# Expert phase of the MoE: the row layout of the weight halves with matching transposes, the width of the accumulating matmuls, and the place of the POOL drain

A Trainium2 kernel in Tile, reviewed for correctness before it was run.

## The reference

~~~python
import math
import jax, jax.numpy as jnp
from jax import lax
import numpy as np
D_MODEL = 1024
BATCH = 1
SEQ = 1024
DEPTH = 1
HG_HEADS = 4
HG_DK = 128
HG_DV = 128
HG_WIDTH = HG_HEADS * HG_DK
HG_CHUNK = 64
DA_HEADS = 4
DA_HEAD = 64
DA_VDIM = 2 * DA_HEAD
DA_QK_WIDTH = DA_HEADS * 2 * DA_HEAD
DA_WIDTH = DA_HEADS * DA_VDIM
Q_BLOCK = 128
ROPE_THETA = 10000.0
N_GROUPS = 4
EXPERTS_PER_GROUP = 8
N_EXPERTS = N_GROUPS * EXPERTS_PER_GROUP
TOP_K = 2
D_FF_EXPERT = 512
MOE_BLOCK = 128
EPS = 1e-6
IN_COLS = 4 * HG_WIDTH + 2 * DA_QK_WIDTH + DA_WIDTH + 2 * D_MODEL
kernel_name = "hybrid_hgrn2_diffattn_hiermoe"
def rms_norm(x, gain):
    xf = x.astype(jnp.float32)
    y = xf * lax.rsqrt(jnp.mean(xf * xf, axis=-1, keepdims=True) + EPS)
    return (y * gain.astype(jnp.float32)).astype(x.dtype)
def rope(x, pos):
    half = x.shape[-1] // 2
    inv = ROPE_THETA ** (-jnp.arange(half, dtype=jnp.float32) / half)
    ang = pos.astype(jnp.float32)[:, None] * inv[None, :]
    cos = jnp.cos(ang)[None, :, None, :]
    sin = jnp.sin(ang)[None, :, None, :]
    x1, x2 = x[..., :half].astype(jnp.float32), x[..., half:].astype(jnp.float32)
    return jnp.concatenate([x1 * cos - x2 * sin, x1 * sin + x2 * cos], axis=-1).astype(x.dtype)
def hgrn2_chunked(q, k, v, log_f):
    B, S, H, DK = q.shape
    DV = v.shape[-1]
    C = HG_CHUNK
    NC = S // C
    def to_chunks(t):
        return t.astype(jnp.float32).reshape(B, NC, C, H, t.shape[-1]).transpose(1, 0, 3, 2, 4)
    qc, kc, vc, gc = to_chunks(q), to_chunks(k), to_chunks(v), to_chunks(log_f)
    causal = jnp.tril(jnp.ones((C, C), dtype=bool))
    def step(state, inp):
        qi, ki, vi, gi = inp
        b = jnp.cumsum(gi, axis=-2)
        b_ref = b[..., C // 2 - 1:C // 2, :]
        q_rel = qi * jnp.exp(b - b_ref)
        k_rel = ki * jnp.exp(b_ref - b)
        scores = jnp.einsum('bhtk,bhsk->bhts', q_rel, k_rel)
        scores = jnp.where(causal, scores, 0.0)
        o = (jnp.einsum('bhts,bhsv->bhtv', scores, vi)
             + jnp.einsum('bhtk,bhkv->bhtv', qi * jnp.exp(b), state))
        b_end = b[..., -1:, :]
        k_end = ki * jnp.exp(b_end - b)
        new_state = (jnp.exp(b_end[..., 0, :])[..., None] * state
                     + jnp.einsum('bhsk,bhsv->bhkv', k_end, vi))
        return new_state, o
    state0 = jnp.zeros((B, H, DK, DV), jnp.float32)
    _, o = lax.scan(step, state0, (qc, kc, vc, gc))
    return o.transpose(1, 0, 3, 2, 4).reshape(B, S, H, DV)
def diff_attention(q1, q2, k1, k2, v, lam):
    B, S, H, D = q1.shape
    NQ = S // Q_BLOCK
    scale = D ** -0.5
    key_pos = jnp.arange(S)
    def block(i):
        start = i * Q_BLOCK
        qb1 = lax.dynamic_slice_in_dim(q1, start, Q_BLOCK, axis=1)
        qb2 = lax.dynamic_slice_in_dim(q2, start, Q_BLOCK, axis=1)
        qpos = start + jnp.arange(Q_BLOCK)
        mask = key_pos[None, :] <= qpos[:, None]
        def probs(qb, kk):
            s = jnp.einsum('bqhd,bshd->bhqs', qb, kk).astype(jnp.float32) * scale
            return jax.nn.softmax(jnp.where(mask, s, -jnp.inf), axis=-1)
        a = probs(qb1, k1) - lam * probs(qb2, k2)
        return jnp.einsum('bhqs,bshv->bqhv', a.astype(v.dtype), v)
    o = lax.map(block, jnp.arange(NQ))
    return o.transpose(1, 0, 2, 3, 4).reshape(B, S, H, v.shape[-1])
def hier_moe(xn, w_rg, b_rg, w_re, b_re, w1, w3, w2):
    B, S, D = xn.shape
    T = B * S
    xt = xn.reshape(T, D)
    g_logits = (xt @ w_rg).astype(jnp.float32) + b_rg.astype(jnp.float32)
    g_sel = jnp.argmax(g_logits, axis=-1)
    g_w = jnp.max(jax.nn.softmax(g_logits, axis=-1), axis=-1, keepdims=True)
    e_logits = ((xt @ w_re).astype(jnp.float32) + b_re.astype(jnp.float32)).reshape(
        T, N_GROUPS, EXPERTS_PER_GROUP)
    e_in_group = jnp.sum(e_logits * jax.nn.one_hot(g_sel, N_GROUPS, dtype=jnp.float32)[:, :, None], axis=1)
    top_v, top_i = lax.top_k(e_in_group, TOP_K)
    e_w = jax.nn.softmax(top_v, axis=-1) * g_w
    A = T * TOP_K
    expert_id = (g_sel[:, None] * EXPERTS_PER_GROUP + top_i).reshape(A).astype(jnp.int32)
    token_id = jnp.repeat(jnp.arange(T, dtype=jnp.int32), TOP_K)
    weight = e_w.reshape(A)
    order = jnp.argsort(expert_id)
    se = expert_id[order]
    counts = jnp.zeros((N_EXPERTS,), jnp.int32).at[expert_id].add(1)
    padded = (counts + MOE_BLOCK - 1) // MOE_BLOCK * MOE_BLOCK
    pad_end = jnp.cumsum(padded)
    pad_start = pad_end - padded
    start = jnp.cumsum(counts) - counts
    dest = pad_start[se] + jnp.arange(A, dtype=jnp.int32) - start[se]
    P = A + N_EXPERTS * MOE_BLOCK
    NB = P // MOE_BLOCK
    buf_tok = jnp.full((P,), T, jnp.int32).at[dest].set(token_id[order])
    buf_w = jnp.zeros((P,), jnp.float32).at[dest].set(weight[order])
    block_start = jnp.arange(NB, dtype=jnp.int32) * MOE_BLOCK
    block_expert = jnp.minimum(
        jnp.sum(pad_end[None, :] <= block_start[:, None], axis=1), N_EXPERTS - 1).astype(jnp.int32)
    x_pad = jnp.concatenate([xt, jnp.zeros((1, D), xt.dtype)], axis=0)
    def run_block(args):
        tok, w, e = args
        xb = x_pad[tok]
        hid = jax.nn.silu(xb @ w1[e]) * (xb @ w3[e])
        return (hid @ w2[e]) * w[:, None].astype(xb.dtype)
    y = lax.map(run_block, (buf_tok.reshape(NB, MOE_BLOCK), buf_w.reshape(NB, MOE_BLOCK), block_expert))
    out = jnp.zeros((T + 1, D), xt.dtype).at[buf_tok].add(y.reshape(P, D))
    return out[:T].reshape(B, S, D)
def setup_inputs(seed: int = 0) -> dict:
    key = jax.random.key(seed)
    ks = jax.random.split(key, 20)
    def nrm(k, shape, scale):
        return jax.random.normal(k, shape, jnp.float32) * scale
    def gain(k, shape):
        return 1.0 + nrm(k, shape, 0.02)
    return {
        "x": nrm(ks[0], (BATCH, SEQ, D_MODEL), 1.0),
        "norm_mix": gain(ks[1], (DEPTH, D_MODEL)),
        "w_in": nrm(ks[2], (DEPTH, D_MODEL, IN_COLS), D_MODEL ** -0.5),
        "hg_lb": nrm(ks[3], (DEPTH + 1, HG_WIDTH), 0.1),
        "hg_out_norm": gain(ks[4], (DEPTH, HG_DV)),
        "da_q_norm": gain(ks[5], (DEPTH, DA_HEAD)),
        "da_k_norm": gain(ks[6], (DEPTH, DA_HEAD)),
        "da_lambda": nrm(ks[7], (DEPTH, 4, DA_HEAD), 0.1),
        "da_out_norm": gain(ks[8], (DEPTH, DA_VDIM)),
        "w_branch_hg": nrm(ks[9], (DEPTH, HG_WIDTH, D_MODEL), HG_WIDTH ** -0.5),
        "w_branch_da": nrm(ks[10], (DEPTH, DA_WIDTH, D_MODEL), DA_WIDTH ** -0.5),
        "w_out": nrm(ks[11], (DEPTH, D_MODEL, D_MODEL), D_MODEL ** -0.5),
        "norm_moe": gain(ks[12], (DEPTH, D_MODEL)),
        "w_router_group": nrm(ks[13], (DEPTH, D_MODEL, N_GROUPS), D_MODEL ** -0.5),
        "b_router_group": nrm(ks[14], (DEPTH, N_GROUPS), 0.01),
        "w_router_expert": nrm(ks[15], (DEPTH, D_MODEL, N_EXPERTS), D_MODEL ** -0.5),
        "b_router_expert": nrm(ks[16], (DEPTH, N_EXPERTS), 0.01),
        "w1": nrm(ks[17], (DEPTH, N_EXPERTS, D_MODEL, D_FF_EXPERT), D_MODEL ** -0.5),
        "w3": nrm(ks[18], (DEPTH, N_EXPERTS, D_MODEL, D_FF_EXPERT), D_MODEL ** -0.5),
        "w2": nrm(ks[19], (DEPTH, N_EXPERTS, D_FF_EXPERT, D_MODEL), D_FF_EXPERT ** -0.5),
    }
def reference(x, norm_mix, w_in, hg_lb, hg_out_norm, da_q_norm, da_k_norm, da_lambda,
              da_out_norm, w_branch_hg, w_branch_da, w_out, norm_moe, w_router_group,
              b_router_group, w_router_expert, b_router_expert, w1, w3, w2):
    B, S, _ = x.shape
    pos = jnp.arange(S)
    widths = [HG_WIDTH] * 4 + [DA_QK_WIDTH, DA_QK_WIDTH, DA_WIDTH, D_MODEL, D_MODEL]
    splits = [int(v) for v in np.cumsum(widths)[:-1]]
    lb_all = jnp.cumsum(jax.nn.softmax(hg_lb.astype(jnp.float32), axis=0), axis=0)
    for l in range(DEPTH):
        h = rms_norm(x, norm_mix[l])
        proj = h @ w_in[l]
        hq, hf, hi, hog, dq, dk, dv, gate_hg, gate_da = jnp.split(proj, splits, axis=-1)
        lb = lb_all[l]
        f = lb + (1.0 - lb) * jax.nn.sigmoid(hf.astype(jnp.float32))
        heads_hg = lambda t: t.reshape(B, S, HG_HEADS, t.shape[-1] // HG_HEADS)
        o_hg = hgrn2_chunked(heads_hg(hq), heads_hg(1.0 - f), heads_hg(hi), heads_hg(jnp.log(f)))
        o_hg = rms_norm(o_hg, hg_out_norm[l]) * jax.nn.silu(heads_hg(hog).astype(jnp.float32))
        y_hg = o_hg.reshape(B, S, HG_WIDTH).astype(x.dtype) @ w_branch_hg[l]
        qn = rope(rms_norm(dq.reshape(B, S, 2 * DA_HEADS, DA_HEAD), da_q_norm[l]), pos)
        kn = rope(rms_norm(dk.reshape(B, S, 2 * DA_HEADS, DA_HEAD), da_k_norm[l]), pos)
        qn = qn.reshape(B, S, DA_HEADS, 2, DA_HEAD)
        kn = kn.reshape(B, S, DA_HEADS, 2, DA_HEAD)
        v = dv.reshape(B, S, DA_HEADS, DA_VDIM)
        lam_p = da_lambda[l].astype(jnp.float32)
        lam_init = 0.8 - 0.6 * math.exp(-0.3 * l)
        lam = jnp.exp(jnp.sum(lam_p[0] * lam_p[1])) - jnp.exp(jnp.sum(lam_p[2] * lam_p[3])) + lam_init
        o_da = diff_attention(qn[..., 0, :], qn[..., 1, :], kn[..., 0, :], kn[..., 1, :], v, lam)
        o_da = rms_norm(o_da, da_out_norm[l]) * (1.0 - lam_init)
        y_da = o_da.reshape(B, S, DA_WIDTH).astype(x.dtype) @ w_branch_da[l]
        mixed = jax.nn.sigmoid(gate_hg) * y_hg + jax.nn.sigmoid(gate_da) * y_da
        x = x + (mixed @ w_out[l]).astype(x.dtype)
        x = x + hier_moe(rms_norm(x, norm_moe[l]), w_router_group[l], b_router_group[l],
                         w_router_expert[l], b_router_expert[l], w1[l], w3[l], w2[l]).astype(x.dtype)
    return x
_drawn_inputs = setup_inputs
def setup_inputs(seed=0):
    import zlib
    import numpy as np
    out = dict(_drawn_inputs(seed))
    spreads = {}
    factors = {'hg_out_norm': 16.346,
     'da_q_norm': 2.914,
     'da_k_norm': 2.943,
     'b_router_group': 10.884,
     'b_router_expert': 23.804,
     'da_out_norm': 13.068,
     'norm_moe': 4.297}
    for name, (base, spread) in spreads.items():
        noise = np.random.default_rng([zlib.crc32(name.encode()), seed]).standard_normal(out[name].shape)
        drawn = base * np.exp(spread * noise) if base else spread * noise
        out[name] = __import__('jax').numpy.asarray(drawn.astype(out[name].dtype))
    for name, factor in factors.items():
        out[name] = (out[name] * factor).astype(out[name].dtype)
    return out
~~~

## The kernel before

This version passed the check below.

Parts that the change does not touch are left out, as marked.

~~~python
import itertools
import math
from contextlib import ExitStack
import numpy as np
import concourse.bass as bass
import concourse.tile as tile
from concourse import mybir
from concourse import bacc as _bacc
from concourse._compat import with_exitstack
from concourse.bass_utils import run_bass_kernel_spmd as _run
F32 = mybir.dt.float32
F32R = mybir.dt.float32r
BF = mybir.dt.bfloat16
I32 = mybir.dt.int32
AF = mybir.ActivationFunctionType
OP = mybir.AluOpType
AX = mybir.AxisListType
PSUM = bass.MemoryType.PSUM
S = 1024
D = 1024
NT = S // 128
KB = D // 128
H = 4
HG = 512
NG = 4
EG = 8
NE = 32
FF = 512
EPS = 1e-6
FAR = 2048
C = 96
AHEAD = 2
DEEP = 4
FIRST_LOADS = 9
HELD = 15
LEAD = 3
EXTRA = 2
AGAIN = 3
LATE = 2
WAIT = mybir.DependencyInfo(mybir.DependencyClass.Sync, mybir.DependencyReason.DATA)
AFTER = mybir.DependencyInfo(mybir.DependencyClass.NoSync, mybir.DependencyReason.DATA)
PRIO = 4000
SCHED = {"0": [1, 0, 1, 99],
# ... lines 44 to 50 left out
LAM_INIT = 0.8 - 0.6 * math.exp(-0.3 * 0)
C_HQ, C_HF, C_HI, C_HOG, C_DQ, C_DK, C_DV, C_GH, C_GD = (
    0, 512, 1024, 1536, 2048, 2560, 3072, 3584, 4608)
def rows(ap, n=128):
    return bass.AP(tensor=ap.tensor, offset=ap.offset, ap=[[0, n]] + [list(d) for d in ap.ap])
@with_exitstack
def tile_hybrid(ctx, tc, x, norm_mix, w_in, hg_lb, hg_out_norm, da_q_norm, da_k_norm, da_lambda,
# ... lines 58 to 62 left out
    def pool(stack, name, bufs=1, side=None, space=None):
        kw = {} if space is None else {"space": space}
        return stack.enter_context(tc.tile_pool(name=name, bufs=bufs, side=side, reuse_waits="tile", **kw))
# ... lines 66 to 78 left out
    ident = cst.tile([128, 128], F32, name="ident")
    identb = cst.tile([128, 128], BF, name="identb")
    cmask = cst.tile([128, 128], BF, name="cmask")
    hmask = cst.tile([128, 128], F32, name="hmask")
    upper = cst.tile([128, 128], BF, name="upper")
    onesb = cst.tile([128, 128], BF, name="onesb")
# ... lines 85 to 99 left out
    nhalf = cst.tile([128, 8], F32, name="nhalf")
    gp.memset(nhalf, -0.5)
    def rstd_of(ss, n, width, tag):
        r = small.tile([128, width], F32, tag=tag, name=tag)
# ... lines 104 to 106 left out
    def rstd_of_two(ss):
        r = small.tile([128, 1], F32, tag="r1", name="r1")
        ve.scalar_tensor_tensor(r, ss[:, 0:1], EPS, ss[:, 1:2], op0=OP.add, op1=OP.add)
        gp.tensor_tensor(r, r, nhalf[:, :1], op=OP.pow)
        return r
    def split(hi, lo, src):
        sc.activation(hi, src, AF.Copy)
        ve.tensor_sub(lo, src, hi.bitcast(F32))
    def place_for(slot, dt=F32R):
        p_, tag = slot
        return p_.tile([128, 2048], dt, tag=tag, name=tag)
    pairs = itertools.cycle([[(units, f"u{i}"), (units, f"u{i + 1}")] for i in (0, 2, 4)])
    def staged():
        return stage.tile([128, 1024], F32, tag="st", name="st")
    def load_unit(w, segs, kbs=KB, slots=None, staging=staged, later=None):
        parts = [place_for(s_).rearrange("p (k c) -> p k c", k=kbs) for s_ in slots or next(pairs)]
        k = kbs // 2
# ... lines 124 to 133 left out
        return parts
    def passes(ps, lhs, rhs):
        kbs = lhs[0].shape[1]
        for i, (a, b) in enumerate(((0, 0), (0, 1), (1, 0))):
            for k in range(kbs):
                te.matmul(ps, lhs[a][:, k], rhs[b][:, k], start=i == 0 and k == 0, stop=i == 2 and k == kbs - 1)
            yield
    def three(ps, lhs, rhs):
        for _ in passes(ps, lhs, rhs):
            pass
    mix = ExitStack()
    hpool = pool(mix, "hT", side="right")
    hT = [[hpool.tile([128, KB, 512], F32R, name=f"h{n}{i}") for n in "hl"] for i in range(2)]
    def proj_t(t, unit, c0, n):
        ps = pmm.tile([128, 512], F32, tag="mm", name="mm")
# ... lines 149 to 152 left out
    def proj_f(i, unit, c0):
        ps = pmm.tile([128, 512], F32, tag="mm", name="mm")
# ... lines 155 to 159 left out
    def gate(j, unit):
        for b in range(2):
            for i in range(2):
                ps = pmm.tile([128, 512], F32, tag="mm", name="mm")
# ... lines 164 to 166 left out
                th = small.tile([128, 512], F32, tag="ostage", name="gth", bufs=2)
# ... lines 168 to 174 left out
    with ExitStack() as st:
        hg = pool(st, "hgv")
        vh = [hg.tile([128, HG], F32, name=f"vh{t}") for t in range(NT)]
        with ExitStack() as sa:
            xin = pool(sa, "xin", bufs=3, side="right")
            gmix = pool(sa, "gmix", side="right").tile([128, D], F32, name="gmix")
            sc.dma_start(gmix, rows(norm_mix[0]))
            def norm_in(t):
                xt = xin.tile([128, D], F32, name="xt")
# ... lines 184 to 188 left out
                ht = xin.tile([128, D], F32, name="ht")
                if t == 0:
                    ss = small.tile([128, 2], F32, tag="ss2", name="ss2")
# ... lines 192 to 194 left out
                else:
                    ss = small.tile([128, 1], F32, tag="ss", name="ss")
# ... lines 197 to 202 left out
                for g in range(2):
                    ps = ptr.tile([128, 4, 128], F32, tag="tr", name="tr")
# ... lines 205 to 221 left out
        gh = [hg.tile([128, HG], F32, name=f"gh{t}") for t in range(NT)]
        hgn = hg.tile([128, 128], F32, name="hgn")
        sc.dma_start(hgn, rows(hg_out_norm[0]))
        ve.tensor_scalar(hgn, hgn, 0.5, None, op0=OP.mult)
        lbr = hg.tile([8, 128], F32, name="lbr")
        sc.dma_start(lbr, hg_lb.rearrange("a (h p) -> (a h) p", p=128))
        lps = ptr.tile([128, 8], F32, tag="tr", name="tr")
        te.transpose(lps, lbr, ident[:8, :8])
        lbt = hg.tile([128, 8], F32, name="lbt")
        ve.tensor_copy(lbt, lps)
        lbm = hg.tile([128, 4], F32, name="lbm")
        ve.tensor_tensor(lbm, lbt[:, :4], lbt[:, 4:], op=OP.max)
        lbe = hg.tile([128, 8], F32, name="lbe")
# ... lines 235 to 237 left out
        lb = hg.tile([128, 4], F32, name="lb")
        lb1 = hg.tile([128, 4], F32, name="lb1")
# ... lines 240 to 243 left out
        d0 = hg.tile([128, S], F32, name="d0")
        gp.memset(d0, 0.0)
        gp.memset(d0.rearrange("p (a b) -> p a b", b=32)[:, :, 0:1], 1.0)
        def hg_gate_unit(u):
            unit = load_unit(win, [(C_HOG + u * 256, 256)])
            for t in range(NT):
                ps = proj_t(t, unit, 0, 256)
                th = small.tile([128, 256], F32, tag="hgth", name="hgth", bufs=2)
# ... lines 252 to 256 left out
        for h in range(H):
            unit = load_unit(win, [(C_HF + h * 128, 128), (C_HQ + h * 128, 128)]) if h else unit0
            f = hg.tile([128, S], F32, name="f")
# ... lines 260 to 263 left out
            kr = hg.tile([128, S], F32, name="kr")
            ve.tensor_scalar(kr, f, -1.0, 1.0, op0=OP.mult, op1=OP.add)
            c = hg.tile([128, S], F32, name="c")
            ve.tensor_tensor_scan(c, d0, f, 1.0, op0=OP.max, op1=OP.mult)
            qr = hg.tile([128, S], F32, name="qr")
# ... lines 269 to 275 left out
            tot = hg.tile([128, 8, 4], F32, name="tot")
            inv = hg.tile([128, 8, 2], F32, name="inv")
            ve.tensor_copy(tot, c5[:, :, :, 31])
            ve.tensor_copy(inv, r5[:, :, 0::2, 31])
            es = hg.tile([128, 8, 7], F32, name="es")
            t01 = hg.tile([128, 8, 1], F32, name="t01")
# ... lines 282 to 294 left out
            qi = hg.tile([128, S], F32, name="qi")
            ke = hg.tile([128, S], F32, name="ke")
            ka = hg.tile([128, 8, 64], F32, name="ka")
            qb = hg.tile([128, 8, 64], F32, name="qb")
# ... lines 299 to 316 left out
            kt = hg.tile([128, 8, 128], F32, name="kt")
            for g in range(2):
                ps = ptr.tile([128, 4, 128], F32, tag="tr", name="tr")
# ... lines 320 to 322 left out
            on = [hg.tile([128, 4, 128], F32, name=f"on{g}") for g in range(2)]
            prev = None
            for p in range(8):
                cs = slice(p * 128, (p + 1) * 128)
                vp = vh[p][:, h * 128:(h + 1) * 128]
                ps = ptr.tile([128, 192], F32, tag="tr", name="tr")
                te.matmul(ps[:, 0:128], kr[:, cs], qr[:, cs], start=True, stop=True)
                te.matmul(ps[0:64, 128:192], ka[:, p, :], qb[:, p, :], start=True, stop=True)
                sT = hg.tile([128, 128], F32, name="sT", bufs=2)
                ve.tensor_mul(sT, ps[:, 0:128], hmask)
                sc.activation(sT[0:64, 64:128], ps[0:64, 128:192], AF.Copy)
                po = psc.tile([128, 1024], F32, tag="sc", name="sc")
# ... lines 335 to 337 left out
                if p < 7:
                    te.matmul(po[:, 512:640], kt[:, p, :], vp, start=True, stop=True)
                    new = hg.tile([128, 128], F32, name="state", bufs=2)
# ... lines 341 to 346 left out
                ss = small.tile([128, 1], F32, tag="ss", name="ss")
                sq = small.tile([128, 128], F32, tag="sq", name="sq", bufs=2)
# ... lines 349 to 352 left out
            for g in range(2):
                ps = ptr.tile([128, 4, 128], F32, tag="tr", name="tr")
                for p in range(4):
                    te.transpose(ps[:, p, :], on[g][:, p, :], ident)
                os_ = small.tile([128, 512], F32, tag="ostage", name="ostage", bufs=2)
# ... lines 358 to 362 left out
    don = da.tile([128, 128], F32, name="don")
    nlam = da.tile([128, 1], F32, name="nlam")
    vd = [da.tile([128, 256], F32, name=f"vd{t}") for t in range(NT)]
    q2 = [da.tile([128, 2, 512], F32R, name=f"q2{i}") for i in range(2)]
    kh = [da.tile([128, 2, 512], F32R, name=f"kh{i}") for i in range(2)]
    kl = [da.tile([128, 2, 512], F32R, name=f"kl{i}") for i in range(2)]
# ... lines 369 to 371 left out
    cg = prep_pool.tile([128, NT, 2, 2, 32], F32, name="cg", bufs=1)
    sg = prep_pool.tile([128, NT, 2, 2, 32], F32, name="sg", bufs=1)
    with ExitStack() as tmp:
        tp = pool(tmp, "datmp")
        cost = tp.tile([128, NT, 32], F32, name="cost")
        sint = tp.tile([128, NT, 32], F32, name="sint")
        sc.dma_start(cost, cos.rearrange("(t p) c -> p t c", p=128))
        sc.dma_start(sint, sin.rearrange("(t p) c -> p t c", p=128))
        qkg = tp.tile([128, 2, 2, 32], F32, name="qkg")
# ... lines 381 to 391 left out
        lamt = tp.tile([128, 4, 64], F32, name="lamt")
        sc.dma_start(lamt, rows(da_lambda[0]))
        lp = tp.tile([128, 2, 64], F32, name="lp")
        ve.tensor_mul(lp, lamt[:, 0::2, :], lamt[:, 1::2, :])
        ls = tp.tile([128, 2], F32, name="ls")
# ... lines 397 to 403 left out
    def rotate(t, unit):
        ps = proj_t(t, unit, 0, 256)
        qk = prep_pool.tile([128, 4, 64], F32, name="qk")
        t1 = prep_pool.tile([128, 4, 64], F32, name="t1")
        t2 = prep_pool.tile([128, 4, 64], F32, name="t2")
        sc.activation(qk.rearrange("p a b -> p (a b)"), ps[:, :256], AF.Copy)
        ve.tensor_mul(t1, qk, qk)
        ss4 = small.tile([128, 4], F32, tag="ss4", name="ss4")
# ... lines 412 to 420 left out
        dup = prep_pool.tile([128, 4, 2, 64], F32, name="dup")
# ... lines 422 to 424 left out
    def columns(t, dup):
        pt = ptr.tile([128, 4, 128], F32, tag="tr", name="tr")
# ... lines 427 to 433 left out
    class Softmax:
# ... lines 435 to 447 left out
        def softmax(self, m, ps):
            n = (self.t + 1) * 128
            mx = small.tile([128, 1], F32, tag="mx", name="mx")
            ve.reduce_max(mx, ps, axis=AX.X)
            ve.tensor_scalar(mx, mx, -0.125, None, op0=OP.mult)
            pr = wk.tile([128, S], F32, name=f"p{m}", bufs=2 - m)
            sm = small.tile([128, 1], F32, tag=f"sm{m}", name=f"sm{m}")
# ... lines 455 to 457 left out
            if m:
                self.rr = rr = small.tile([128, 2], F32, tag="rr", name="rr")
                ve.reciprocal(rr[:, 0:1], self.sums[0])
                ve.reciprocal(rr[:, 1:2], self.sums[1])
                cc = small.tile([128, 1], F32, tag="cc", name="cc")
# ... lines 463 to 465 left out
        def weigh(self, *ms):
            n = (self.t + 1) * 128
            with tc.high_priority(offset=PRIO):
                tile_ = psc.tile([128, 1024], F32, tag="sc", name="sc")
# ... lines 470 to 474 left out
        def turn(self):
            with tc.high_priority(offset=PRIO):
                self.aT = wk.tile([128, NT, 128], F32, name="aT", bufs=1)
                for g in range((self.t + 4) // 4):
                    m_ = min(4, self.t + 1 - 4 * g)
                    pt = ptr.tile([128, 4, 128], F32, tag="tr", name="tr")
# ... lines 481 to 483 left out
        def attend(self, h, o):
            with tc.high_priority(offset=PRIO):
                po = pmm.tile([128, 512], F32, tag="mm", name="mm")
# ... lines 487 to 489 left out
                o1 = wk.tile([128, 128], F32, name="o1")
                ve.tensor_scalar(o1, po[:, :128], self.rr[:, 0:1], None, op0=OP.mult)
                ss = small.tile([128, 1], F32, tag="ss", name="ss")
                sq = small.tile([128, 128], F32, tag="sq", name="sq", bufs=2)
# ... lines 494 to 496 left out
    def store(h, t, on):
        pt = ptr.tile([128, 4, 128], F32, tag="tr", name="tr")
        for s_ in range(4):
            te.transpose(pt[:, s_, :], on[:, s_, :], ident)
        os_ = small.tile([128, 512], F32, tag="ostage", name="ostage", bufs=2)
        sc.activation(os_, pt.rearrange("p a b -> p (a b)"), AF.Copy)
        sy.dma_start(d_oda[h, :, (t - 3) * 128:(t + 1) * 128], os_)
    moe = ExitStack()
    last = H - 1
    od, later = None, []
    def keep(t, on):
        pt = ptr.tile([128, 4, 128], F32, tag="tr", name="tr")
        for s_ in range(2):
            te.transpose(pt[:, s_, :], on[:, s_, :], ident)
        split(*(od[t // 2][:, z, 3].rearrange("p (a b) -> p a b", b=128) for z in range(2)), pt[:, 0:2])
    def branch(b, q, jj, unit, oh, ol):
        th = small.tile([128, 512], F32, tag="ostage", name="th", bufs=2).rearrange("p (j c) -> p j c", j=2)
        sy.dma_start(th, d_gate[jj:jj + 2, b, :, q * 256:(q + 1) * 256].rearrange("j p c -> p j c"))
        ps = pmm.tile([128, 2, 256], F32, tag="mm", name="mm")
# ... lines 516 to 519 left out
        if b:
            for j in range(2):
                gated = small.tile([128, 256], F32, tag="hgth", name="gated", bufs=2)
                ve.scalar_tensor_tensor(gated, th[:, j], 1.0, ps[:, j], op0=OP.add, op1=OP.mult)
                gp.tensor_add(g[:, j], g[:, j], gated)
        else:
            ve.scalar_tensor_tensor(g, th, 1.0, ps, op0=OP.add, op1=OP.mult)
    def load_branch(w, c):
        return load_unit(w[0], [(c, 512)], 4)
    def first_branch():
        parts = {}
        def load(q):
            raw = staged().rearrange("p (h c) -> p h c", h=H)
            sy.dma_start(raw, d_ohg[:, :, q * 256:(q + 1) * 256].rearrange("h p c -> p h c"))
            parts[q] = [hgp.tile([128, H, 256], F32R, tag=n, name=n) for n in ("hgh", "hgl")]
# ... lines 535 to 538 left out
        for q0 in (0, 2):
            for half in range(2):
                for q in (q0, q0 + 1):
                    for jj in (4 * half, 4 * half + 2):
                        branch(0, q, jj, ubs[0][half], *parts[q])
                        if half and jj == 6 and q < 2:
                            load(q + 2)
                        yield
# ... lines 547 to 576 left out
    with tc.manual_schedule(engines={mybir.EngineType.PE}):
        for h in range(H):
# ... lines 579 to 613 left out
            if h == last:
                step(fb, steps_b)
            pair = 2 if h == last else 4
            on = None
            for t in range(NT):
# ... lines 619 to 626 left out
                if h < last:
                    step(filler, steps_m[h][t])
                else:
                    step(fb if t < 7 else sb, steps_m[h][t])
                if t % pair == 0:
                    on = wk.tile([128, 4, 128], F32, name="on")
# ... lines 633 to 635 left out
                if t % pair == pair - 1:
                    later.append(lambda h=h, t=t, on=on: keep(t, on) if h == last else store(h, t, on))
                loads_at.get(16 * h + 8 + t, lambda: None)()
                if h < last:
                    step(filler, steps_a[h][t])
                elif t < 7:
                    step(fb, steps_a[h][t])
                    if t == 6:
                        step(fb, 99)
                        ubs[1].append(load_branch(w_branch_da, 512))
                        step(sb, SCHED["e"][0])
                else:
                    step(sb, SCHED["e"][1])
        hgs.close()
# ... lines 650 to 659 left out
        def load_wo(u, slots, later=None):
            def staging():
                tag, n = next(more)
                return xp.tile([128, D], F32, tag=tag, name=tag, bufs=n)
            wo.append(load_unit(w_out[0], [(u * 256, 256)], slots=slots, staging=staging, later=later))
        wo, mh, ml = [], [], []
        def merged(q, slot):
            mh.append(place_for(s_mh[q]).rearrange("p (k c) -> p k c", k=KB))
            ml.append(place_for(slot).rearrange("p (k c) -> p k c", k=KB))
            for ks in (slice(0, 4), slice(4, 8)):
                split(mh[q][:, ks], ml[q][:, ks], mg[q][:, ks])
        s_ml = [s_x[0], s_mg[0], s_mg[1], s_d1[0]]
# ... lines 672 to 689 left out
    wts = rp.tile([128, NT, 2], F32, name="wts")
    oh_all = rp.tile([128, NT, 2, NE], F32, name="oh_all")
    rk_all = rp.tile([128, NT, 2], F32, name="rk_all")
    iop = rp.tile([128, 128], F32, name="iop")
    gp.iota(iop, pattern=[[1, 128]], base=0, channel_multiplier=0, allow_small_or_imprecise_dtypes=True)
    tokn = rp.tile([128, NT], F32, name="tokn")
    gp.iota(tokn, pattern=[[128, NT]], base=-FAR, channel_multiplier=1, allow_small_or_imprecise_dtypes=True)
    tok_tab = rp.tile([C, NE], I32, name="tok_tab")
    tf = rp.tile([C, 2, NE], F32, name="tf")
    ob = rp.tile([128, NT, NE], BF, name="ob")
    seen = [rp.tile([128, NE], BF, name=f"seen{i}") for i in range(NT)]
    over_at = rp.tile([1, 16], F32, name="over_at")
    gp.iota(over_at, pattern=[[C, 16]], base=C, channel_multiplier=0, allow_small_or_imprecise_dtypes=True)
    rounds = rp.tile([1, 1], I32, name="rounds")
    def slot_sums(ps, t, first):
        for k in range(2):
            rh = rp.tile([128, C], F32, tag="rh", name="rh", bufs=4)
            if first is None:
                ve.tensor_scalar(rh, iop[:, :C], rk_all[:, t, k:k + 1], None, op0=OP.is_equal)
            else:
                ve.tensor_scalar(rh, iop[:, :C], first, rk_all[:, t, k:k + 1], op0=OP.add, op1=OP.is_equal)
            tv = rp.tile([128, 2, NE], F32, tag="tv", name="tv", bufs=4)
            ve.tensor_scalar(tv[:, 0], oh_all[:, t, k], tokn[:, t:t + 1], None, op0=OP.mult)
            ve.tensor_scalar(tv[:, 1], oh_all[:, t, k], wts[:, t, k:k + 1], None, op0=OP.mult)
            te.matmul(ps, rh, tv.rearrange("p a b -> p (a b)"), start=t == 0 and k == 0,
                      stop=t == NT - 1 and k == 1)
    def halves_of(w):
        n = w.shape[0] // 256
        return [w.rearrange("(g p k) f -> g p (k f)", g=2, k=n)[g] for g in range(2)]
    todo, fetched, loads, gathers = [], [], [], []
    for e in range(NE):
        v1, v3, v2 = (halves_of(w[0, e]) for w in (w1, w3, w2))
        todo += [v[g] for g in range(2) for v in (v1, v3)]
        todo += v2
    for e in range(NE - 1):
        at, n = 6 * e + 4, 4 if e < NE - 2 else 2
        todo[at:at + 2 + n] = todo[at + 2:at + 2 + n] + todo[at:at + 2]
    todo.reverse()
# ... lines 728 to 730 left out
    def slots_in_turn():
        yield from early
        while True:
            yield from early[:AGAIN]
            yield from free_slots
# ... lines 736 to 738 left out
    def fetch(src=None):
        raw = place_for(next(raw_slots), F32)
        ins = sy.dma_start(raw, todo.pop() if src is None else src)
        if src is None:
            n = AHEAD if len(loads) < FIRST_LOADS else DEEP
            if len(loads) >= n:
                tc.add_manual_dep(ins.ins, loads[-n].ins.name, WAIT, reason="few loads at once")
            if len(loads) == HELD:
                tc.add_manual_dep(ins.ins, gathers[1].ins.name, WAIT, reason="the first tokens first")
            loads.append(ins)
        fetched.append(raw)
    with fst:
        gmoe = wp.tile([128, D], F32, name="gmoe")
        sc.dma_start(gmoe, rows(norm_moe[0]))
        wr = wp.tile([128, KB, 36], F32, name="wr")
        sc.dma_start(wr[:, :, 0:4], w_rg[0].rearrange("(k p) c -> p k c", p=128))
        sc.dma_start(wr[:, :, 4:36], w_re[0].rearrange("(k p) c -> p k c", p=128))
        gk = wp.tile([KB, 128], F32, name="gk")
        sc.dma_start(gk, norm_moe[0].rearrange("(k p) -> k p", p=128))
        gps = ptr.tile([128, KB], F32, tag="tr", name="tr")
        te.transpose(gps, gk, ident[:KB, :KB])
        ve.tensor_tensor(wr, wr, gps[:, :, None].to_broadcast([128, KB, 36]), op=OP.mult)
        br = wp.tile([128, 36], F32, name="br")
        sc.dma_start(br[:, 0:4], rows(b_rg[0]))
        sc.dma_start(br[:, 4:36], rows(b_re[0]))
        run8 = wp.tile([128, NT, 4, 8], F32, name="run8")
        gp.memset(run8, 1.0)
        gp.memset(run8[:, :, :, 0:1], 0.0)
        run4 = wp.tile([128, NT, 4], F32, name="run4")
        gp.memset(run4, 1.0)
        gp.memset(run4[:, :, 0:1], 0.0)
        lg_all = wp.tile([128, NT, 36], F32, name="lg_all")
        tabp = psc.tile([128, 1024], F32, tag="sc", name="sc")
        x2s, xTs = {}, {}
        def project(t, u):
            if u == 0:
                xt = xts.pop(t)
                x2s[t] = [xt, xp.tile([128, D], F32, tag="xn", name="xn", bufs=2),
                          small.tile([128, 2], F32, tag="ss2", name="ss2"), None]
            if u % 2 == 0:
                x2s[t][3] = pmm.tile([128, 512], F32, tag="mm", name="mm")
# ... lines 780 to 782 left out
            if u % 2:
                n = u // 2
                cs = slice(n * 512, (n + 1) * 512)
                ve.scalar_tensor_tensor(x2[:, cs], ps, 0.5, x2[:, cs], op0=OP.mult, op1=OP.add)
                sc.activation(xn[:, cs], x2[:, cs], AF.Square, scale=1.0 / 32, accum_out=ss[:, n:n + 1])
        xts = {}
        def residual(t):
            xts[t] = xp.tile([128, D], F32, tag="x2", name="x2", bufs=3)
            sy.dma_start(xts[t], x[0, t * 128:(t + 1) * 128, :])
        def normed(t):
            x2, xn, ss, ps = x2s[t]
            queue = sc if t == NT - 1 else sy
            ve.scalar_tensor_tensor(xn, x2, rs[t], gmoe, op0=OP.mult, op1=OP.mult)
            queue.dma_start(d_xn[t * 128:(t + 1) * 128, :], xn)
            queue.dma_start(out[0, t * 128:(t + 1) * 128, :], x2)
        def turn_x2(t, g):
            if g == 0:
                xTs[t] = xp.tile([128, KB, 128], F32, name="xnT", bufs=1)
            pt = ptr.tile([128, 4, 128], F32, tag="tr", name="tr")
            for k in range(4):
                te.transpose(pt[:, k, :], x2s[t][0][:, (4 * g + k) * 128:(4 * g + k + 1) * 128], ident)
            sc.activation(xTs[t][:, 4 * g:4 * g + 4], pt, AF.Copy)
        pls = {}
        def logits(t, g):
            if g == 0:
                pls[t] = ptr.tile([128, 36], F32, tag="tr", name="tr")
            for k in range(4 * g, 4 * g + 4):
                te.matmul(pls[t], xTs[t][:, k, :], wr[:, k, :], start=k == 0, stop=k == KB - 1)
            if g:
                ve.scalar_tensor_tensor(lg_all[:, t], pls[t], rs[t], br, op0=OP.mult, op1=OP.add)
        def route(t0, t1):
            n = t1 - t0
            def col(tag, *w):
                return wp.tile([128, NT, *w], F32, tag=tag, name=tag)[:, t0:t1]
            def first(vals, m, run, oh, tag):
                eq = col(tag, *vals.shape[2:])
                ve.tensor_tensor(eq, vals, m, op=OP.is_equal)
                cum = col(tag + "c", *vals.shape[2:])
                flat = "p t g e -> p (t g e)" if len(vals.shape) == 4 else "p t g -> p (t g)"
                ve.tensor_tensor_scan(cum.rearrange(flat), run[:, t0:t1].rearrange(flat), eq.rearrange(flat), 0.0,
                                      op0=OP.mult, op1=OP.add)
                ve.scalar_tensor_tensor(oh, cum, 1.0, eq, op0=OP.is_equal, op1=OP.mult)
            wide = [128, n, 4, 8]
# ... lines 826 to 828 left out
            m1, m2, gm, go = col("m1", 4), col("m2", 4), col("gm", 1), col("go", 4)
            ve.reduce_max(m1, lx, axis=AX.X)
            ve.reduce_max(gm, lg, axis=AX.X)
            first(lx, m1[:, :, :, None].to_broadcast(wide), run8, e1, "fe")
            first(lg, gm.to_broadcast([128, n, 4]), run4, go, "fg")
            ve.scalar_tensor_tensor(ex2, e1, -3e38, lx, op0=OP.mult, op1=OP.add)
            ve.reduce_max(m2, ex2, axis=AX.X)
            first(ex2, m2[:, :, :, None].to_broadcast(wide), run8, e2, "fe")
            for k, e_ in enumerate((e1, e2)):
# ... lines 838 to 843 left out
            gs = col("gs", 1)
            ve.reduce_sum(gs, gd, axis=AX.X)
            ve.tensor_sub(m2, m2, m1)
            ve.tensor_mul(m2, m2, go)
            ve.reduce_sum(df, m2, axis=AX.X)
            sc.activation(df, df, AF.Exp)
            dn = col("dn", 1)
            ve.scalar_tensor_tensor(dn, df, 1.0, gs, op0=OP.add, op1=OP.mult)
            ve.reciprocal(wts[:, t0:t1, 0:1], dn)
            ve.tensor_mul(wts[:, t0:t1, 1:2], wts[:, t0:t1, 0:1], df)
            for t in range(t0, t1):
                if t:
                    ve.tensor_add(seen[t], seen[t - 1], ob[:, t])
                else:
                    ve.tensor_copy(seen[0], ob[:, 0])
        def rank(t0, t1):
            pc = ptr.tile([128, NT, NE], F32, tag="tr", name="tr")
            for t in range(t0, t1):
                te.matmul(pc[:, t], upper, ob[:, t], start=True, stop=t == 0)
                if t:
                    te.matmul(pc[:, t], onesb, seen[t - 1], start=False, stop=True)
            rt_ = wp.tile([128, NE], F32, name="rt_")
            for t in range(t0, t1):
# ... lines 867 to 872 left out
        with tc.manual_schedule(engines={mybir.EngineType.PE}):
            rs = {}
            residual(0)
            for t in range(NT):
# ... lines 877 to 898 left out
                project(t, 3)
                with tc.high_priority(offset=PRIO if last else 0):
                    rs[t] = rstd_of_two(x2s[t][2])
                if not last:
                    normed(t)
                if t < 7 and t % 2 or t == 0:
                    for _ in range(2 if t else 3):
                        fetch()
            logits(7, 0)
# ... lines 908 to 917 left out
        with tc.high_priority(offset=PRIO):
            ve.tensor_scalar(tok_tab, tabp[:C, 0:32], float(FAR), None, op0=OP.add)
        ve.tensor_copy(tf.rearrange("p a b -> p (a b)"), tabp[:C, 0:64])
    smalls.close()
# ... lines 922 to 924 left out
    xgs = [ex.tile([C, D], F32, name=f"xg{i}") for i in range(2)]
    for g_ in xgs:
        gp.memset(g_, 0.0)
    free_slots += [(exs, f"ex{i}") for i in range(EXTRA)]
    def count():
        pn = ptr.tile([128, NE], F32, tag="tr", name="tr")
        te.matmul(pn, onesb, seen[NT - 1], start=True, stop=True)
        mxn = exg.tile([1, 1], F32, name="mxn")
        ve.reduce_max(mxn, pn[0:1, :], axis=AX.X)
        over = exg.tile([1, 16], F32, name="over")
        ve.tensor_scalar(over, over_at, mxn, None, op0=OP.is_lt)
        ve.reduce_sum(mxn, over[:, :(S - 1) // C], axis=AX.X)
        ve.tensor_copy(rounds, mxn)
    ready = []
    def ahead(src=None):
        if src is None and not (todo or fetched):
            return
        if src is not None or not fetched:
            fetch(src)
        parts = [place_for(next(part_slots)) for _ in range(2)]
        raw = fetched.pop(0)
        n = 2048 if len(todo) + len(fetched) > 1 or src is not None else 1024
        for c in range(0, 2048, n):
            hi, lo, r_ = (v[:, c:c + n] for v in parts + [raw])
            sc.activation(hi, r_, AF.Copy)
            (gp if c else ve).tensor_sub(lo, r_, hi.bitcast(F32))
        ready.append(parts)
    def gather(e, tok):
        ins = gp.indirect_dma_start(xgs[e % 2], None, d_xn, bass.IndirectOffsetOnAxis(ap=tok[:, e:e + 1], axis=0),
                                    bounds_check=S - 1, oob_is_err=False)
        gathers.append(ins)
    def turn(e):
        xh = ex.tile([128, KB, C], F32R, name="xh")
        xl = ex.tile([128, KB, C], F32R, name="xl")
        for g in range(2):
            pt = ptr.tile([128, 4, C], F32, tag="tr", name="tr")
            for k in range(4):
                te.transpose(pt[:, k, :], xgs[e % 2][:, 512 * g + k:512 * (g + 1):4], ident[:C, :C])
            split(xh[:, 4 * g:4 * g + 4], xl[:, 4 * g:4 * g + 4], pt)
        return xh, xl
    def hidden(e, xT, again=False, after=(), hold=False):
        xh, xl = xT
        hp = [psc.tile([C, 512], F32, tag="sc", name="sc") for _ in range(2)]
        hd = ex.tile([C, FF], F32, name="hd")
        for i in range(4):
            g, n = divmod(i, 2)
            if again:
                ahead(halves_of((w1, w3)[n][0, e])[g])
            hi, lo = ready.pop(0)
            cols = [slice(k * 512, (k + 1) * 512) for k in range(4)]
            for a, b in ((xh, hi), (xl, hi), (xh, lo)):
                for k, cs in enumerate(cols):
                    te.matmul(hp[n], a[:, 4 * g + k], b[:, cs], start=g == 0 and k == 0 and a is xh and b is hi,
                              stop=g == 1 and k == 3 and b is lo)
            if i == 3:
                ve.tensor_mul(hd, hd, hp[1])
            for f in after[i] if after else ():
                f()
            if i == 2 and hold:
                sc.activation(hd, hp[0], AF.Silu)
            if not again:
                ahead()
            if i == 2 and not hold:
                sc.activation(hd, hp[0], AF.Silu)
        return hd
    def turn_hidden(hd):
        pt = ptr.tile([128, 4, C], F32, tag="tr", name="tr")
        for k in range(4):
            te.transpose(pt[:, k, :], hd[:, 256 * (k // 2) + k % 2:256 * (k // 2 + 1):2], ident[:C, :C])
        hh = ex.tile([128, 4, C], F32R, name="hh")
        hl = ex.tile([128, 4, C], F32R, name="hl")
        split(hh, hl, pt)
        return hh, hl
    def result(e, hT_, again=False, hold=False):
        hh, hl = hT_
        yp = [pmm.tile([C, 512], F32, tag="mm", name="mm") for _ in range(2)]
        for g in range(2):
            if again:
                ahead(halves_of(w2[0, e])[g])
            hi, lo = ready.pop(0)
            for n in range(2):
                cols = [slice(k * 1024 + n * 512, k * 1024 + (n + 1) * 512) for k in range(2)]
                for a, b in ((hh, hi), (hl, hi), (hh, lo)):
                    for k, cs in enumerate(cols):
                        te.matmul(yp[n], a[:, 2 * g + k], b[:, cs], start=g == 0 and k == 0 and a is hh and b is hi,
                                  stop=g == 1 and k == 1 and b is lo)
            if not again and g == 0:
                ahead()
        if not again and not hold:
            ahead()
        return yp
    def result_of_last(e, hT_):
        hh, hl = hT_
        parts = [ready.pop(0) for _ in range(2)]
        y = ex.tile([C, D], F32, name="y")
        for n in range(2):
            yp = pmm.tile([C, 512], F32, tag="mm", name="mm")
            for g, (hi, lo) in enumerate(parts):
                cols = [slice(k * 1024 + n * 512, k * 1024 + (n + 1) * 512) for k in range(2)]
                for a, b in ((hh, hi), (hl, hi), (hh, lo)):
                    for k, cs in enumerate(cols):
                        te.matmul(yp, a[:, 2 * g + k], b[:, cs], start=g == 0 and k == 0 and a is hh and b is hi,
                                  stop=g == 1 and k == 1 and b is lo)
            w = tf[:, 1, e:e + 1]
            cut = 512 if n == 0 else 256
            at = n * 512
            sc.activation(y[:, at:at + cut], yp[:, :cut], AF.Copy, scale=w)
            if n:
                ve.tensor_scalar(y[:, at + cut:], yp[:, cut:], w, None, op0=OP.mult)
        ins = gp.indirect_dma_start(out[0], bass.IndirectOffsetOnAxis(ap=tok_tab[:, e:e + 1], axis=0), y, None,
                                    bounds_check=S - 1, oob_is_err=False, compute_op=OP.add)
        tc.add_manual_dep(gp.drain().ins, ins.ins.name, AFTER, reason="while the rows land")
    def add(e, yp, row, w):
        y = ex.tile([C, D], F32, name="y")
        for n in range(2):
            sc.activation(y[:, n * 512:(n + 1) * 512], yp[n], AF.Copy, scale=w[:, e:e + 1])
        gp.indirect_dma_start(out[0], bass.IndirectOffsetOnAxis(ap=row[:, e:e + 1], axis=0), y, None,
                              bounds_check=S - 1, oob_is_err=False, compute_op=OP.add)
    with tc.manual_schedule(engines={mybir.EngineType.PE, mybir.EngineType.DVE, mybir.EngineType.Activation}):
        gather(0, tok_tab)
        gather(1, tok_tab)
        for _ in range(LEAD):
            ahead()
        count()
        turned = {0: turn(0)}
        gather(2, tok_tab)
        hds, hTs = {}, {}
        for e in range(NE + 1):
            late = False
            def turn_last():
                if e:
                    hTs[e - 1] = turn_hidden(hds[e - 1])
            def turn_next():
                if e + 1 < NE:
                    turned[e + 1] = turn(e + 1)
                if e + 3 < NE:
                    gather(e + 3, tok_tab)
            if e == NE - 1:
                n_rounds = nc.values_load(rounds[0:1, 0:1], min_val=0, max_val=(S - 1) // C)
            if e < NE:
                after = [[turn_last], [], [], [turn_next]]
                late = e == NE - 1
                if late:
                    yps = []
                    after[1].append(lambda: yps.append(result(e - 1, hTs[e - 1], hold=True)))
                    after[LATE].append(lambda: add(e - 1, yps[0], tok_tab, tf[:, 1]))
                hds[e] = hidden(e, turned[e], after=after, hold=late)
            else:
                turn_last()
                result_of_last(e - 1, hTs[e - 1])
            if e and not late and e < NE:
                yp = result(e - 1, hTs[e - 1])
                add(e - 1, yp, tok_tab, tf[:, 1])
    first = exg.tile([128, 1], F32, name="first")
    ve.memset(first, 0.0)
    with tc.For_i(0, n_rounds, 1):
        ve.tensor_scalar(first, first, float(C), None, op0=OP.add)
        ps = psc.tile([C, 64], F32, tag="sc", name="sc")
        for t in range(NT):
            slot_sums(ps, t, first)
        tf2 = ex.tile([C, 2, NE], F32, name="tf2")
        ve.tensor_copy(tf2.rearrange("p a b -> p (a b)"), ps)
        row = ex.tile([C, NE], I32, name="row2")
        ve.tensor_scalar(row, tf2[:, 0], float(FAR), None, op0=OP.add)
        for e in range(NE):
            gather(e, row)
            add(e, result(e, turn_hidden(hidden(e, turn(e), again=True)), again=True), row, tf2[:, 1])
    moe.close()
def host_tables():
    half = 32
    inv = (10000.0 ** (-np.arange(half, dtype=np.float64) / half)).astype(np.float32)
    ang = np.arange(S, dtype=np.float32)[:, None] * inv[None, :]
    return np.cos(ang), np.sin(ang)
NAMES = ["x", "norm_mix", "w_in", "hg_lb", "hg_out_norm", "da_q_norm", "da_k_norm", "da_lambda", "da_out_norm",
         "w_branch_hg", "w_branch_da", "w_out", "norm_moe", "w_router_group", "b_router_group",
         "w_router_expert", "b_router_expert", "w1", "w3", "w2"]
def kernel(x, norm_mix, w_in, hg_lb, hg_out_norm, da_q_norm, da_k_norm, da_lambda, da_out_norm, w_branch_hg,
# ... lines 1102 to 1107 left out
    arrays += list(host_tables())
    nc = _bacc.Bacc("TRN2", target_bir_lowering=False, num_devices=1)
    aps, feed = [], {}
    for i, a in enumerate(arrays):
        name = f"in_{i}_dram"
        aps.append(nc.dram_tensor(name, a.shape, mybir.dt.from_np(a.dtype), kind="ExternalInput").ap())
        feed[name] = a
    out = nc.dram_tensor("out_0_dram", (1, S, D), F32, kind="ExternalOutput").ap()
    with tile.TileContext(nc, schedule_with_timeline_sim=True) as tc:
        tile_hybrid(tc, *aps, out)
    r = _run(nc, [feed], core_ids=[0])
    return r.results[0]["out_0_dram"]
~~~

## The change

Each expert weight matrix is now seen as 128 partitions of consecutive rows, and a half is a range of columns of that view. The transposes of the tokens and of the hidden activations take columns with a stride of 8 and 4, so that the contraction rows match. The middle matmuls of each accumulation run as two instructions of 256 columns, while the opening and closing ones keep the full 512. The POOL drain moves from behind the last scatter to a quieter point two experts earlier.

~~~diff
--- before.py
+++ after.py
@@ -713,10 +713,10 @@
             ve.tensor_scalar(tv[:, 1], oh_all[:, t, k], wts[:, t, k:k + 1], None, op0=OP.mult)
             te.matmul(ps, rh, tv.rearrange("p a b -> p (a b)"), start=t == 0 and k == 0,
                       stop=t == NT - 1 and k == 1)
     def halves_of(w):
-        n = w.shape[0] // 256
-        return [w.rearrange("(g p k) f -> g p (k f)", g=2, k=n)[g] for g in range(2)]
+        v = w.rearrange("(p k) f -> p (k f)", p=128)
+        return [v[:, g * 2048:(g + 1) * 2048] for g in range(2)]
     todo, fetched, loads, gathers = [], [], [], []
     for e in range(NE):
         v1, v3, v2 = (halves_of(w[0, e]) for w in (w1, w3, w2))
         todo += [v[g] for g in range(2) for v in (v1, v3)]
@@ -958,11 +958,14 @@
         xl = ex.tile([128, KB, C], F32R, name="xl")
         for g in range(2):
             pt = ptr.tile([128, 4, C], F32, tag="tr", name="tr")
             for k in range(4):
-                te.transpose(pt[:, k, :], xgs[e % 2][:, 512 * g + k:512 * (g + 1):4], ident[:C, :C])
+                te.transpose(pt[:, k, :], xgs[e % 2][:, 4 * g + k::KB], ident[:C, :C])
             split(xh[:, 4 * g:4 * g + 4], xl[:, 4 * g:4 * g + 4], pt)
         return xh, xl
+    def in_two(ps, lhs, rhs, start, stop):
+        for zs in [slice(0, 512)] if start or stop else [slice(0, 256), slice(256, 512)]:
+            te.matmul(ps[:, zs], lhs, rhs[:, zs], start=start, stop=stop)
     def hidden(e, xT, again=False, after=(), hold=False):
         xh, xl = xT
         hp = [psc.tile([C, 512], F32, tag="sc", name="sc") for _ in range(2)]
         hd = ex.tile([C, FF], F32, name="hd")
@@ -973,10 +976,10 @@
             hi, lo = ready.pop(0)
             cols = [slice(k * 512, (k + 1) * 512) for k in range(4)]
             for a, b in ((xh, hi), (xl, hi), (xh, lo)):
                 for k, cs in enumerate(cols):
-                    te.matmul(hp[n], a[:, 4 * g + k], b[:, cs], start=g == 0 and k == 0 and a is xh and b is hi,
-                              stop=g == 1 and k == 3 and b is lo)
+                    in_two(hp[n], a[:, 4 * g + k], b[:, cs], g == 0 and k == 0 and a is xh and b is hi,
+                           g == 1 and k == 3 and b is lo)
             if i == 3:
                 ve.tensor_mul(hd, hd, hp[1])
             for f in after[i] if after else ():
                 f()
@@ -989,9 +992,9 @@
         return hd
     def turn_hidden(hd):
         pt = ptr.tile([128, 4, C], F32, tag="tr", name="tr")
         for k in range(4):
-            te.transpose(pt[:, k, :], hd[:, 256 * (k // 2) + k % 2:256 * (k // 2 + 1):2], ident[:C, :C])
+            te.transpose(pt[:, k, :], hd[:, k::4], ident[:C, :C])
         hh = ex.tile([128, 4, C], F32R, name="hh")
         hl = ex.tile([128, 4, C], F32R, name="hl")
         split(hh, hl, pt)
         return hh, hl
@@ -1005,10 +1008,10 @@
             for n in range(2):
                 cols = [slice(k * 1024 + n * 512, k * 1024 + (n + 1) * 512) for k in range(2)]
                 for a, b in ((hh, hi), (hl, hi), (hh, lo)):
                     for k, cs in enumerate(cols):
-                        te.matmul(yp[n], a[:, 2 * g + k], b[:, cs], start=g == 0 and k == 0 and a is hh and b is hi,
-                                  stop=g == 1 and k == 1 and b is lo)
+                        in_two(yp[n], a[:, 2 * g + k], b[:, cs], g == 0 and k == 0 and a is hh and b is hi,
+                               g == 1 and k == 1 and b is lo)
             if not again and g == 0:
                 ahead()
         if not again and not hold:
             ahead()
@@ -1022,25 +1025,26 @@
             for g, (hi, lo) in enumerate(parts):
                 cols = [slice(k * 1024 + n * 512, k * 1024 + (n + 1) * 512) for k in range(2)]
                 for a, b in ((hh, hi), (hl, hi), (hh, lo)):
                     for k, cs in enumerate(cols):
-                        te.matmul(yp, a[:, 2 * g + k], b[:, cs], start=g == 0 and k == 0 and a is hh and b is hi,
-                                  stop=g == 1 and k == 1 and b is lo)
+                        in_two(yp, a[:, 2 * g + k], b[:, cs], g == 0 and k == 0 and a is hh and b is hi,
+                               g == 1 and k == 1 and b is lo)
             w = tf[:, 1, e:e + 1]
             cut = 512 if n == 0 else 256
             at = n * 512
             sc.activation(y[:, at:at + cut], yp[:, :cut], AF.Copy, scale=w)
             if n:
                 ve.tensor_scalar(y[:, at + cut:], yp[:, cut:], w, None, op0=OP.mult)
-        ins = gp.indirect_dma_start(out[0], bass.IndirectOffsetOnAxis(ap=tok_tab[:, e:e + 1], axis=0), y, None,
-                                    bounds_check=S - 1, oob_is_err=False, compute_op=OP.add)
-        tc.add_manual_dep(gp.drain().ins, ins.ins.name, AFTER, reason="while the rows land")
+        gp.indirect_dma_start(out[0], bass.IndirectOffsetOnAxis(ap=tok_tab[:, e:e + 1], axis=0), y, None,
+                              bounds_check=S - 1, oob_is_err=False, compute_op=OP.add)
     def add(e, yp, row, w):
         y = ex.tile([C, D], F32, name="y")
         for n in range(2):
             sc.activation(y[:, n * 512:(n + 1) * 512], yp[n], AF.Copy, scale=w[:, e:e + 1])
-        gp.indirect_dma_start(out[0], bass.IndirectOffsetOnAxis(ap=row[:, e:e + 1], axis=0), y, None,
-                              bounds_check=S - 1, oob_is_err=False, compute_op=OP.add)
+        ins = gp.indirect_dma_start(out[0], bass.IndirectOffsetOnAxis(ap=row[:, e:e + 1], axis=0), y, None,
+                                    bounds_check=S - 1, oob_is_err=False, compute_op=OP.add)
+        if row is tok_tab and e == NE - 3:
+            tc.add_manual_dep(gp.drain().ins, ins.ins.name, AFTER, reason="while POOL has nothing to do")
     with tc.manual_schedule(engines={mybir.EngineType.PE, mybir.EngineType.DVE, mybir.EngineType.Activation}):
         gather(0, tok_tab)
         gather(1, tok_tab)
         for _ in range(LEAD):
~~~

## The check

The check is the build for the chip, then a run in the instruction-level simulator with its race detector on. The run must end, and the outputs must be finite and agree with the reference within bounds. The ways it can end:

A. it passes
B. a data race: two accesses to the same memory (SBUF, PSUM or DRAM) that nothing orders, a PSUM bank conflict among them
C. a semaphore race: a wait that different increments can meet, or an increment or clear that is not ordered with a wait and can change what the wait sees
D. deadlock or hang: instructions wait on each other for ever, whether the build finds the cycle, the simulator stops, or the run times out
E. NaN or inf turns up in an output or on the way
F. wrong values: finite, but they differ from the reference by more than the check allows
G. a read of memory that was never written or still holds another tile's data, or an access out of bounds
H. the build refuses the kernel: no space, an operand or instruction that the hardware rules do not allow, or a check of the builder such as low-precision accumulation
I. the chip stops the program with an error

## The review, before the run

**Contraction layout (highest risk of wrong values).**
- For w1 and w3, `w.rearrange("(p k) f -> p (k f)", p=128)` gives k = 8 and rows of 4096 elements.
- Half g, `v[:, g * 2048:(g + 1) * 2048]`, holds local k = 0..3. Partition p, column block k is therefore weight row 8p + 4g + k.
- `turn` puts `xgs[e % 2][:, 4 * g + k::KB]` into `pt[:, k, :]`, then into `xh[:, 4 * g + k]`. Partition p of that block is x column 4g + k + 8p. The two agree.
- For w2, k = 4 and half g holds blocks 2g and 2g+1, so the row is 4p + 2g + k.
- `hd[:, k::4]` fills `hh[:, k]` with column k + 4p, and `result` uses `a[:, 2 * g + k]`, which is 4p + 2g + k. These agree too.
- `result_of_last` uses the same indices with `enumerate(parts)`.
- The overflow rounds call the same `halves_of`, `turn` and `turn_hidden`, so no caller keeps the old order.

**Slice bounds.** The worst start, 7 with step 8 in 1024 columns, gives 128 elements. Start 3 with step 4 in 512 also gives 128. Open stepped slices that need rounding up are already in use, as in `lamt[:, 1::2, :]`. The old code's `1:256:2` form rounded up in the same way.

**Queue of weights.** `todo` still receives w1[0], w3[0], w1[1], w3[1] and then the w2 halves. `ready.pop(0)` consumes them in the order it did before. Each source is [128, 2048] with 8 KiB contiguous runs, so the destination tile and the number of loads do not change.

**PSUM accumulation (`in_two`).**
- Each of `hp[n]`, `yp[n]` and `yp` is [96, 512] fp32, exactly one 2 KiB bank. The Trainium skill's PSUM page says that a start clears the written bits of the whole bank in the quadrants written.
- Two half-width starts would therefore destroy an accumulation spread over the bank. That is not done here: `[slice(0, 512)] if start or stop` keeps the start whole, so it sets the bits of all 512 columns.
- Each later pair adds columns 0:256 and 256:512 once, and the stop covers both halves.
- In `hidden`, one bank gets 24 logical products: 1 start, 22 split into 44, and 1 stop. In `result` it is 12 products: 1, 10 split into 20, and 1. Every column gets every product once.
- fp32r at N = 256, and output at column 256 of a bank, both occur in `branch`, which passed.

**Readers of PSUM.** Silu of `hp[0]` is traced after i == 2, and the multiply by `hp[1]` after i == 3's stop. PE is under manual schedule and matmuls finish in order, so Tile's wait on the last writer covers both halves. ACT and DVE gain no new overlap on a bank.

**Reused buffers.** `turn(e + 1)` is traced before `gather(e + 3, tok_tab)`, which overwrites the same `xgs` parity. The strided reads stay inside that tile and Tile tracks them. Stale rows and dropped out-of-range tokens behave as before. `hd` is fully written before `turn_hidden`.

**The drain (least trusted place).**
- `row is tok_tab and e == NE - 3` is true once, for add(29) in trip e = 30. Inside the dynamic loop `row` is another tile, so no drain enters it.
- The edge is NoSync and only orders the drain after the scatter on POOL. Removing the old drain loses no data ordering.
- Tile's own dependencies on `out` still order the scatters.
- POOL work can now follow the drain: the last `gp.tensor_sub` pieces and two scatters. None of the earlier POOL work needs a result from behind the drain, so no cycle forms.

**Instruction count.** An expert goes from 72 to 136 matmuls, about 2000 more over 32 experts. No loop, slot count or explicit semaphore value depends on that number. The altered timeline could reorder POOL or SP work, but tile slots and first-write order are unchanged.

**Numerics.** The three-product fp32r scheme is unchanged. Only the order of summation differs, and routing is computed earlier.

Chances: A 0.91, B 0.02, C 0.01, D 0.02, E 0.005, F 0.015, G 0.005, H 0.01, I 0.005.

Forecast: A

## The result

The version passed the check. It also gave the right result on a Trainium2 chip.

## Which parts matter

Each of these was run through the same check:

- the change without its part at lines 977 to 993 (from `te.matmul(hp[n], a[:, 4 * g + k], b[:, cs], start=g == 0 and k == 0 an`) of the kernel before: gave wrong values ("output 0 (1, 1024, 1024): relative error 1.096e+00 (under 2e-2 is asked for); farthest at (0, 540, 439): 24.61219596862793 for -64.25928497314453")
- the change without its part at lines 1034 to 1042 (from `ins = gp.indirect_dma_start(out[0], bass.IndirectOffsetOnAxis(ap=tok_t`) of the kernel before: passed the check

## Why

**Rows of w1 and w3 against the tokens.** The new view `v = w.rearrange("(p k) f -> p (k f)", p=128)` has k = 8. Block k of half g holds weight row 8p + 4g + k on partition p. `turn` now reads `xgs[e % 2][:, 4 * g + k::KB]`, which puts x column 4g + k + 8p on partition p. Rows and columns agree for every g, k and p.

The old view put row 512g + 4p + k there, and the old transposes matched that. Old transposes with the new view would agree only where 512g + 4p + k = 8p + 4g + k. That is p = 0 for g = 0 and p = 127 for g = 1, one partition in 128. That mix was not run.

**Rows of w2 against the hidden values.** Here k = 4, and block k of half g holds row 4p + 2g + k. `te.transpose(pt[:, k, :], hd[:, k::4], ident[:C, :C])` gives column 4p + k, and the matmul takes `a[:, 2 * g + k]`, so the two agree.

The first run with a part left out covers this. Lines 977 to 993 hold both the middle matmuls of `hidden` and the transposes of `turn_hidden`. With them put back, the hidden values lie at 256g + 2p + k while the weights lie at 4p + 2g + k. These match only at p = 0 for g = 0 and p = 127 for g = 1, which is 4 rows of 512. Nearly every product pairs the wrong terms, all finite, which fits "relative error 1.096e+00".

The run does not separate the two pieces. The arithmetic does: a whole 512-column matmul in `hidden` adds the same products, so only the transposes can account for the error.

**Accumulation in a bank.** Each `[C, 512]` fp32 tile is one 2 KiB bank. The Trainium skill's "PSUM — Partial Sum Buffer" says that a start clears the written bits of the whole bank on the quadrants it writes, whichever columns it covers. `[slice(0, 512)] if start or stop` keeps the opening matmul whole, so it sets the bits of all 512 columns. Both halves then add. In `hidden` one bank gets 1 + 44 + 1 matmuls for 24 products, and every column gets each product once.

Had the start been halved, the second start would have cleared the bits of columns 0 to 255. The next matmul there would have overwritten the first product instead of adding to it. That was not run.

**Readers.** The Silu on `hp[0]` is traced after i == 2 and the multiply by `hp[1]` after i == 3. In both cases the bank's stop has been issued, and Tile orders the readers behind the writers.

**The drain.** `if row is tok_tab and e == NE - 3` holds once, for expert 29. Its edge is `AFTER`, a NoSync dependency, as it was behind the last scatter. The second run put the old placement back and passed, so the result does not depend on which of the two places is used; no run leaves the drain out altogether. The order among the scatters into `out` comes from Tile.

**What stays open.** No run shows how many trips the loop over `n_rounds` made, so the overflow path rests on reading: it calls the same helpers. The changes to `turn` and to the two `result` functions were not isolated. No timing is shown, so whether the change is faster is unknown.

## On a chip

A simulator pass alone does not show how a chip treats the written bits of PSUM and the accumulating scatters into `out`; the skill's PSUM page says that a mistake with those bits gives wrong numbers and no error. Here the version also gave the right result on a Trainium2 chip, so for this input that is closed by the result shown. Inputs that route more tokens to an expert, and thus change the trips of the overflow loop, are not shown.

## The review in hindsight

The review forecast A and was right. The deciding step was writing each layout as a row formula and comparing it with its consumer: "so the row is 4p + 2g + k" against "`hd[:, k::4]` fills `hh[:, k]` with column k + 4p". The run that left out the transposes of `turn_hidden`, together with the hidden matmuls, shows that a slip there gives wrong values.

The second sound step was to reject halved starts by the size of the cleared region, "Two half-width starts would therefore destroy an accumulation spread over the bank", and then to see that the code keeps them whole.

It named the drain as the least trusted place. The second run shows that the check passes with the drain in either place, so the row layout was the more sensitive part. The review did rank that first as a risk of wrong values.

One support was weaker than it reads. "both occur in `branch`, which passed" speaks of matmuls in lines that are left out. The tile `[128, 2, 256]` and the readers `ps[:, j]` make it likely, but the printed code does not show it.

## What to carry to other kernels

When a change alters how a weight's rows map to partitions and blocks, write the row number as a formula in p, g and k for the weights and for the transposed operand, and compare them for every consumer. A mismatch can stay finite and build cleanly; here, leaving out the part that holds one of the transposes gave a relative error above 1. When accumulating matmuls are cut into column pieces whose accumulations are open at once in one bank, check that one start alone opens the bank, on the first matmul issued there and over every quadrant that the pieces write (here it also covers the full width), because a start clears the written bits of the whole bank on its quadrants.
